# A change to a kernel

A Trainium2 kernel in raw Bass. Each change is traced through the code before it is run; then its result is given, and at the end why.

## The inputs

From the reference program:

~~~python
D_MODEL = 1024
BATCH = 1
SEQ = 256
DEPTH = 2
PLE_DIM = 256
N_EVEN = (DEPTH + 1) // 2
N_ODD = DEPTH // 2
DA_HEADS = 4
DA_HEAD_DIM = 64
DA_V_DIM = 2 * DA_HEAD_DIM
DA_QK_WIDTH = DA_HEADS * 2 * DA_HEAD_DIM
DA_WIDTH = DA_HEADS * DA_V_DIM
ROPE_THETA = 500000.0
ROT_DIM = DA_HEAD_DIM // 4
Q_BLOCK = 128
SC_WIDTH = 512
SC_WIDTH_CONV = 3
EVEN_IN_WIDTH = 3 * DA_QK_WIDTH // 2 * 2 // 2 * 0 + DA_QK_WIDTH * 2 + DA_WIDTH + 3 * SC_WIDTH
GM_WIDTH = D_MODEL
GM_GROUPS = 8
GM_GROUP_CH = GM_WIDTH // GM_GROUPS
GM_CHUNK = 128
D_FF = 2816
N_EXPERTS = 8
TOP_K = 2
MOE_BLOCK = 256
RMS_EPS = 1e-6
LN_EPS = 1e-5
HEAD_DIM = 64
D_MIX = D_MODEL
N_MIXERS = 4
N_GROUP_HEADS = D_MIX // (N_MIXERS * HEAD_DIM)
QB = 128
NEG = -1e30
TINY = 1e-30
BIG = 1e9
SWA_HEADS = N_GROUP_HEADS
SWA_KV_HEADS = 2
SWA_WINDOW = 128
MLA_HEADS = N_GROUP_HEADS
MLA_Q_RANK = 3 * D_MODEL // 16
MLA_KV_RANK = D_MODEL // 8
MLA_NOPE = 64
MLA_ROPE = 32
MLA_V = 64
ROPE_THETA_2 = 10000.0
NSA_CMP_LEN = 32
def setup_inputs(seed=0):
    out = dict(first_inputs(seed))
    for name, value in second_inputs(seed + 1).items():
        if name != "x":
            out[name + "_2"] = value
    return out
def setup_inputs(seed=0):
    import zlib
    import numpy as np
    out = dict(_drawn_inputs(seed))
    spreads = {}
    factors = {'ln_ple': 3.44,
     'c_ln_b': 4.944,
     'norm_mix_g_2': 8.0,
     'norm_mlp_g_2': 4.542,
     'b_ada_2': 2.674,
     'swa_sinks_2': 28.112,
     'mla_q_norm_g_2': 8.0,
     'mla_kv_norm_g_2': 8.0,
     'nsa_cmp_pos_k_2': 8.0,
     'nsa_cmp_pos_v_2': 31.15,
     'nsa_cmp_k_w1_2': 4.334,
     'nsa_cmp_k_w2_2': 4.198,
     'final_norm_g_2': 8.293}
    for name, (base, spread) in spreads.items():
        noise = np.random.default_rng([zlib.crc32(name.encode()), seed]).standard_normal(out[name].shape)
        drawn = base * np.exp(spread * noise) if base else spread * noise
        out[name] = jnp.asarray(drawn.astype(out[name].dtype))
    for name, factor in factors.items():
        out[name] = (out[name] * factor).astype(out[name].dtype)
    return out
~~~

## The kernel

This version passes the check below. Parts that the changes do not touch are left out, as marked.

~~~python
import math
from contextlib import ExitStack
import numpy as np
import concourse.bass as bass
from concourse import mybir
F32 = mybir.dt.float32
F32R = mybir.dt.float32r
I32 = mybir.dt.int32
U32 = mybir.dt.uint32
ALU = mybir.AluOpType
ACT = mybir.ActivationFunctionType
AX = mybir.AxisListType
P = 128
D = 1024
S = 256
KT = D // P
QB = S // P
BANK = 512
# ... lines 19 to 26 left out
F2 = 4 * D
# ... lines 28 to 42 left out
IN_BANK = (0, 1, 2, 3, 2, 3, 2)
# ... lines 44 to 55 left out
W_PLE1 = W_MOE + 3 * J1 * NE
W_BLK = W_PLE1 + 5
B_IN, B_V, B_SMALL, B_CMP, B_OUT, B_MLP = 0, 3, 9, 10, 12, 16
# ... lines 59 to 65 stand in the diff
    host, put = None, 0
    for n in range(SLOTS):
        if n in hosts:
            host, first, put = hosts[n], n, 0
        if host is not None:
            l, count = host
            due = ADA_SLOTS * max(0, n - first - 2) // (count - 3)
            order += [("ada", ADA_SLOTS * l + a) for a in range(put, due)]
            put = due
            if n == first + count - 1:
                assert put == ADA_SLOTS
# ... lines 77 to 79 left out
ORDER = stream_order()
PLACE = {what: q for q, what in enumerate(ORDER)}
def ada_before(n):
    q = PLACE["work", n]
    out = []
    while q and ORDER[q - 1][0] == "ada":
# ... lines 86 to 91 left out
    held, before = {}, []
# ... lines 93 to 115 left out
COLS = {}
_at = 0
for _n, _w in [("gain", 80), ("subln", 1), ("conv", 12), ("invf", 1), ("bs", 8), ("router", 64),
               ("iota", 8), ("c", 8), ("bada", 64), ("mlag", 6), ("pos", 64), ("nsac", 2 * NCMP), ("ident", P),
# ... lines 120 to 140 left out
GROUP_BASE = [0, 4, 16]
def swiglu_up(j):
    return 3 * j if j else 1
# ... lines 144 to 151 stand in the diff
        def sem(name):
            return ctx.enter_context(nc.semaphore(name))
        ps = ctx.enter_context(nc.psum_tensor("ps", [P, 8, BANK], F32))
# ... lines 155 to 157 left out
        x_hi = sb("x_hi", [P, KT, S], F32R)
        x_lo = sb("x_lo", [P, KT, S], F32R)
        h_hi = sb("h_hi", [P, 2, BANK], F32R)
        h_lo = sb("h_lo", [P, 2, BANK], F32R)
        resid = sb("resid", [P, QB, D])
        xT = sb("xT", [P, KT, S])
        rows = sb("rows", [P, QB, D])
        ff = sb("ff", [P, 3, BANK])
        arena = sb("arena", [P, 8192])
        grow = sb("grow", [P, 2, D])
        con = sb("con", [P, NCOLS])
        ones = sb("ones", [P, P])
        stat = sb("stat", [P, 16])
        neghalf = sb("neghalf", [P, 8])
# ... lines 172 to 177 stand in the diff
        sink = sb("sink", [P, 2, 4])
        sub8 = sb("sub8", [P, 1])
# ... lines 180 to 195 left out
        def col(name, a=0, n=None):
            lo, hi = COLS[name]
            return con[:, lo + a:(lo + a + n if n is not None else hi)]
        ident = col("ident")
        zqk = arena[:, 0:2048].rearrange("p (t s) -> p t s", s=S)
        zbch = arena[:, 2048:5120].rearrange("p (t s) -> p t s", s=S)
        v1 = arena[:, 5120:6144].rearrange("p (b n) -> p b n", b=QB)
        cos0, sin0 = arena[:, 6144:6400], arena[:, 6400:6656]
        ang, turns = arena[:, 6656:6912], arena[:, 6912:7168]
        u_rows = arena[:, 0:2048].rearrange("p (b n) -> p b n", b=QB)
        v_rows = arena[:, 2048:4096].rearrange("p (b n) -> p b n", b=QB)
        ln_g, ln_b = arena[:, 4096:5120], arena[:, 5120:6144]
        ws = arena[:, 6144:7168].rearrange("p (g t) -> p g t", g=8)
        moe_gain = ln_b
        sel = arena[:, 0:256].rearrange("p (b c) -> p b c", b=QB)
        selg = arena[:, 256:512].rearrange("p (b c) -> p b c", b=QB)
        selT = arena[:, 512:768].rearrange("p (b s) -> p b s", b=QB)
        y_rows = arena[:, 1024:2048]
        act_rows = arena[:, 2048:2560].rearrange("p (q n) -> p q n", q=2)
        hid_rows = arena[:, 2560:3072].rearrange("p (q n) -> p q n", q=2)
        zT = arena[:, 0:NT * S].rearrange("p (t s) -> p t s", s=S)
        v2 = arena[:, 4608:5632].rearrange("p (b n) -> p b n", b=QB)
        qm = arena[:, 5632:6656].rearrange("p (h s) -> p h s", h=4)
        km = arena[:, 6656:7680].rearrange("p (h s) -> p h s", h=4)
        vm = arena[:, 7680:8192].rearrange("p (b n) -> p b n", b=QB)
        blk_hi, blk_lo = (v[:, 2:4, :].rearrange("p a s -> p (a s)").rearrange("p (v l n) -> p v l n", v=2, n=16)
                          for v in (x_hi, x_lo))
        lat_hi, lat_lo = (v[:, :, :].rearrange("p q n -> p (q n)")[:, 0:3 * S].rearrange("p (v s) -> p v s", v=3)
# ... lines 224 to 231 stand in the diff
        score = nc.alloc_sbuf_tensor_at("score", [P, 2, 4, S + 1], F32, offset=score_at)
        w_hi3 = nc.alloc_sbuf_tensor_at("w_hi3", [P, HALF], F32R, offset=score_at)
        w_lo3 = nc.alloc_sbuf_tensor_at("w_lo3", [P, HALF], F32R, offset=score_at + 4 * HALF)
        y_hi = nc.alloc_sbuf_tensor_at("y_hi", [P, D], F32R, offset=top_at)
        y_lo = nc.alloc_sbuf_tensor_at("y_lo", [P, D], F32R, offset=top_at + 4 * D)
# ... lines 237 to 290 left out
        catT_hi = sem("catT_hi")
        catT_kept = sem("catT_kept")
# ... lines 293 to 299 stand in the diff
        resid_ready = sem("resid_ready")
        act_ready = sem("act_ready")
# ... lines 302 to 375 left out
        def _(sp):
            sp.dma_start(resid[:, :, :], x_in.rearrange("(b p) n -> p b n", p=P)).then_inc(resid_in, 16)
            def refill(start, end):
                for q in range(start, end):
                    if q >= RING:
                        kind, n = ORDER[q - RING]
                        sp.wait_ge({"work": lo_ready, "ada": folded}[kind], 2 * (n + 1))
                    sp.dma_start(ring[:, q % RING, :], stream[q]).then_inc(landed[q % RING], 16)
            after_moe = PLACE["work", W_PLE1]
            refill(0, after_moe)
            with sp.If(overflowing(sp)):
                sp.wait_ge(lo_ready, 2 * W_PLE1)
                for i, n in enumerate(slots_by_expert()):
                    if i >= RING:
                        sp.wait_ge(more_lo, 2 * (i + 1 - RING))
                    sp.dma_start(ring[:, i % RING, :], stream[PLACE["work", n]]).then_inc(more_landed[i % RING], 16)
# ... lines 392 to 398 left out
        def _(pe):
# ... lines 400 to 411 left out
            def rowsT(k):
                def turn(t, f):
                    at = ps[:, 4 + f // 2, (f % 2) * S + t * P:(f % 2) * S + (t + 1) * P]
                    c = slice(f * P, (f + 1) * P)
                    return pe.transpose(at, (resid if k == 6 else rows)[:, t, c], ident)
                def scaled(n):
                    pe.wait_ge(rows_scaled, 3 * k + n)
                if k in (1, 4, 6, 7, 9):
                    keep_warm(18, 2)
                scaled(1)
                for f in range(4):
                    turn(0, f)
                scaled(2)
                for f in range(KT):
                    if f == 4:
                        for late in range(4, KT):
                            turn(0, late)
                        scaled(3)
                    last = turn(1, f)
                    if f % 2:
                        last.then_inc(rowsT_ready, 1)
                if k != 4:
                    unsplit[0] = KT * NORM_AT[k]
# ... lines 435 to 507 left out
            def attention_parts(layer):
# ... lines 509 to 553 left out
                def mix(i):
# ... lines 555 to 560 left out
                    elif i >= 2:
# ... lines 562 to 565 left out
                    for u in range(4):
                        o = head_of(kind, u)
                        for kb in range(nkb):
# ... lines 569 to 571 left out
                            elif kind == "swa":
                                v = v2[:, kb, (o // 2) * 64:(o // 2) * 64 + 64]
                            elif kind == "nsas":
                                v = v2[:, kb, 128:192]
                            elif kind == "nsaw":
                                v = v2[:, kb, 192:256]
                            elif kind == "moba":
                                v = v2[:, kb, 256 + o * 64:256 + o * 64 + 64]
                            elif kind == "mla":
# ... lines 581 to 599 left out
            def up(n, banks, j, ready):
                if j >= 2:
                    pe.wait_ge(hid_ready, ready(j - 2))
                for s, b in enumerate(banks):
# ... lines 604 to 613 left out
            def swiglu(n0):
# ... lines 615 to 617 left out
                for j in range(J1 + 1):
                    if j < J1:
                        up(n, [2 * (j % 2), 2 * (j % 2) + 1], j, ready)
                        n += 2
# ... lines 622 to 637 stand in the diff
            rowsT(0)
            tiles(W_QK, 4, 0, True)
            def rotations():
                pe.wait_ge(projT_kept, 4)
                pe.wait_ge(tables_in, 16)
                for t in range(8):
                    last = pe.matmul(ps[:, 4 + t // 2, (t % 2) * S:(t % 2 + 1) * S], col("rot0"), zqk[:, t, :],
# ... lines 645 to 673 left out
            rowsT(1)
# ... lines 675 to 678 left out
                last_rows(2 * (n0 + 4), [[v[:, 0, k * S:(k + 1) * S] for v in (h_hi, h_lo)] for k in range(2)], 4, True)
            pe.wait_ge(folded, 2 * ADA_SLOTS)
            ada_gates((0, 1, 2, 3))
# ... lines 682 to 692 stand in the diff
                pe.wait_ge(vn_ready, t + 1)
                for half in range(2):
# ... lines 695 to 711 left out
            for t in range(QB):
                for k in range(5, KT):
                    if t == 0:
                        w.append(half_slot(u0 + k, 1))
                    if (t, k) == (1, KT - 1):
                        gated_transposes(0)
                    row_part(w[k - 5], t, (x_hi[:, k, :], x_lo[:, k, :]), 4, False, k == KT - 1)
# ... lines 719 to 738 left out
            last_rows(c0 + 5, [(x_hi[:, k, :], x_lo[:, k, :]) for k in range(5, KT)], 4, False)
            rowsT(4)
            keep_warm(4, 2)
            pe.wait_ge(gained, GAINED_AT[4] + 4)
            for t in range(QB):
                for k in range(KT):
                    last = pe.matmul(ps[:, 0, t * 8:(t + 1) * 8], xT[:, k, t * P:(t + 1) * P],
                                     col("router", k * 8, 8), start=k == 0, stop=k == KT - 1)
# ... lines 747 to 749 left out
            pe.matmul(ps[:, 1, 0:8], col("before"), member[:, 0, :], start=True, stop=True)
            pe.matmul(ps[:, 1, 8:16], col("before"), member[:, 1, :], start=True, stop=False)
            pe.matmul(ps[:, 1, 8:16], ones[:, :], member[:, 0, :], start=False, stop=True)
            for t in range(QB):
                last = pe.matmul(ps[:, 1, 16:24], ones[:, :], member[:, t, :], start=t == 0, stop=t == 1)
# ... lines 755 to 832 left out
            def expert(w, turn_, x):
# ... lines 834 to 839 left out
                def up(i, b, k0):
                    for h in range(2):
                        m = weights(2 * i + h, 2)
                        for k in range(2):
                            kk = k0 + 2 * h + k
                            last = product(ps[:, b, :], [v[:, kk, 0:P] for v in (x_hi, x_lo)],
                                           [v[:, k, :] for v in m], kk == 0, kk == KT - 1)
# ... lines 847 to 853 left out
                def down(i, j):
                    pe.wait_ge(w.hidT_lo, e(J1, j + 1))
                    for kk in range(2):
                        m = weights(2 * i + kk, 1)
                        for h in range(2):
                            last = product(ps[:, 4 + h, :], [v[:, j % 2, kk * P:(kk + 1) * P] for v in (h_hi, h_lo)],
                                           [v[:, 0, h * BANK:(h + 1) * BANK] for v in m],
# ... lines 861 to 883 left out
                for t in range(QB):
                    for h in range(2):
                        last = pe.matmul(ps[:, (4, 2)[t] + h, :], selT[:, t, :], y_rows[:, h * BANK:(h + 1) * BANK],
# ... lines 887 to 897 left out
            rowsT(5)
            ple(1, W_PLE1)
            for l in range(2):
                n0 = W_BLK + l * B_ALL
                if l == 0:
# ... lines 903 to 912 stand in the diff
                        if i == 0 and t >= 4:
                            pe.wait_ge(projT_kept, job0 + t - 1)
                        feature_tile(2 * (n0 + IN_AT[t]) + i, IN_BANK[t], i)
# ... lines 916 to 922 stand in the diff
                    pe.wait_ge(gates_kept, 8)
                value_rows(n0 + B_V)
                pe.wait_ge(squares_ready, l + 1)
                pe.matmul(ps[:, 6, 0:S], ones[:, :], scratch[:, 0:S], start=True, stop=True)
                for k, r in enumerate((P, 64)):
                    last = pe.matmul(ps[:, 6, S:2 * S], ones[0:r, :], scratch[0:r, (k + 1) * S:(k + 2) * S],
                                     start=k == 0, stop=k == 1)
                last.then_inc(latsum_ready, 1)
# ... lines 931 to 938 stand in the diff
                    w = half_slot(uq, 2)
                    pe.wait_ge(projT_kept, job0 + IN_SLOTS)
# ... lines 941 to 955 left out
                def mla_values():
# ... lines 957 to 963 left out
                    pe.matmul(ps[:, 3, 0:S], col("rotm"), zT[:, T_REST, :], start=True, stop=True)\
                        .then_inc(mlarot_ready, 1)
                def mla_rotations():
                    pe.wait_ge(mlaheads_kept, 3 * l + 3)
                    pe.wait_ge(kpe_taken, l + 1)
                    for h in range(4):
                        last = pe.matmul(ps[:, 2 + h // 2, (h % 2) * S:(h % 2 + 1) * S], col("rotm"), qm[:, h, :],
# ... lines 971 to 988 left out
                def compressed_heads():
                    pe.wait_ge(cmpact_ready, 2 * l + 2)
                    pe.matmul(ps[:, 7, 32:32 + NCMP], col("cmpw2", 192 * l, P), hidc[:, 0, 0:NCMP],
                              start=True, stop=True)
                    pe.matmul(ps[0:NCMP, 7, 64:128], hidc[:, 1, 0:NCMP], col("cmpw2", 192 * l + P, 64),
# ... lines 994 to 1024 left out
                rowsT(7 + 2 * l)
# ... lines 1026 to 1037 left out
        def _(dve):
# ... lines 1039 to 1043 left out
            split_at, split_end = [0], [2 * W_PLE1]
            def fold(slot):
                l, q = slot // ADA_SLOTS, PLACE["ada", slot]
# ... lines 1047 to 1064 stand in the diff
                    if m % 2 == 0:
                        for slot in ada_before(m // 2):
                            fold(slot)
# ... lines 1068 to 1077 left out
            def split(hi, lo, src):
                link(dve.tensor_copy(hi, src))
                return dve.tensor_tensor(lo, src, hi.bitcast(F32), ALU.subtract)
            roots = [0]
            def root(src, n, scale, eps):
                dve.tensor_scalar(stat[:, 0:n], src, scale, eps, ALU.mult, ALU.add).then_inc(root_asked, 1)
# ... lines 1084 to 1088 left out
            def ask_root(k, t):
                if k == 6:
                    sum_of_squares(6, 2 * t + 2)
                    m, q = stat[:, 2 * t:2 * t + 1], stat[:, 2 * t + 1:2 * t + 2]
                    dve.tensor_scalar(m, stat[:, 8 + 2 * t:9 + 2 * t], 1.0 / D, RMS_EPS, ALU.mult, ALU.add)
                    link(dve.tensor_scalar(q, stat[:, 9 + 2 * t:10 + 2 * t], 1.0 / D, None, ALU.mult))
                    ins = dve.scalar_tensor_tensor(out=q, in0=m, scalar=RMS_EPS, in1=q, op0=ALU.mult, op1=ALU.add)
                elif t == 0:
                    if SQUARES[k] == 2:
                        link(dve.tensor_tensor_reduce(out=rows[:, 0, :], in0=resid[:, 0, :], in1=resid[:, 0, :],
                                                      scale=1.0, scalar=0.0, op0=ALU.mult, op1=ALU.add,
                                                      accum_out=stat[:, 8:9]))
                    else:
                        sum_of_squares(k, 1)
                    ins = dve.tensor_scalar(stat[:, 0:1], stat[:, 8:9], 1.0 / D, RMS_EPS, ALU.mult, ALU.add)
                else:
                    sum_of_squares(k, SQUARES[k] - 1)
                    link(dve.tensor_scalar(stat[:, 1:2], stat[:, 9:10], 1.0 / D, RMS_EPS, ALU.mult, ALU.add))
                    sum_of_squares(k, SQUARES[k])
                    ins = dve.scalar_tensor_tensor(out=stat[:, 1:2], in0=stat[:, 10:11], scalar=1.0 / D,
# ... lines 1109 to 1113 left out
            def scale(k, t):
# ... lines 1115 to 1118 left out
                else:
                    r = stat[:, 2 * t + 1:2 * t + 2] if k == 6 else stat[:, t:t + 1]
                    src, dst = (rows, resid) if k == 6 else (resid, rows)
                    if k == 4:
                        dve.wait_ge(moe_gain_in, 16)
                        for c in (slice(0, BANK), slice(BANK, D)):
# ... lines 1125 to 1129 left out
                    for c in [slice(0, D)] if t == 0 else [slice(0, BANK), slice(BANK, D)]:
                        dve.tensor_scalar(dst[:, t, c], src[:, t, c], r, None, ALU.mult).then_inc(rows_scaled, 1)
            def norm(k, gain, shift=None, next_half=None, before=None, between=None, early=False):
# ... lines 1133 to 1138 left out
                scale(k, 1)
# ... lines 1140 to 1154 left out
                for f in range(KT):
                    for ahead_ in turns.get(f, ()):
                        modulate(ahead_)
                    dve.wait_ge(normed_hi, KT * NORM_AT[k] + (f + 1 if shift is not None else f // 2 * 2 + 2))
# ... lines 1159 to 1172 left out
            def add_branch(k, end, gate=None, first_half=0):
                split_to(2 * end)
                branches[0] += 1
                for t in range(QB):
# ... lines 1177 to 1180 left out
                    src = bank(4 + 2 * t, 2)
                    if gate is not None:
                        link(dve.tensor_tensor(rows[:, t, :], src, gate, ALU.mult))
                        src = rows[:, t, :]
                    soon = gate is None or first_half
                    if t == 0:
                        dve.tensor_tensor(resid[:, t, :], resid[:, t, :], src, ALU.add).then_inc(resid_ready, 2)
# ... lines 1188 to 1197 left out
            def attention_parts(layer):
                groups = attention_groups(layer)
                base = GROUP_BASE[0 if layer is None else layer + 1]
                def soften(i):
# ... lines 1202 to 1204 left out
                    src = bank(score_bank(layer, g, i), 2).rearrange("p (u k) -> p u k", u=4)[:, :, 0:kw]
                    sc = score[:, g % 2, :, 0:kw]
                    m = soft[:, g % 4, 0, :]
                    scale = 96.0 ** -0.5 if kind == "mla" else 0.125
# ... lines 1209 to 1226 left out
                    if kind == "nsac":
                        dve.tensor_scalar(m, m, GUARD, -scale, ALU.max, ALU.mult).then_inc(max_ready, 1)
                    else:
                        dve.tensor_scalar(m, m, -scale, None, ALU.mult).then_inc(max_ready, 1)
                def finish(i):
# ... lines 1232 to 1238 left out
                    src = ps[:, mix_bank(layer, g), 0:4 * w].rearrange("p (u n) -> p u n", u=4)
                    if kind == "diff":
# ... lines 1241 to 1243 left out
                        link_kept(dve.tensor_tensor(tmp, src, bc(coef, P), ALU.mult), g)
# ... lines 1245 to 1248 left out
                    if kind.startswith("nsa"):
# ... lines 1250 to 1254 left out
                        if kind == "nsas":
                            link_kept(dve.tensor_tensor(dst, src, bc(coef, 64), ALU.mult), g)
                        else:
                            tmp = ff[:, 2, 0:256].rearrange("p (u n) -> p u n", u=4)
                            link_kept(dve.tensor_tensor(tmp, src, bc(coef, 64), ALU.mult), g)
# ... lines 1260 to 1264 left out
                    else:
                        dve.wait_ge(mixed_ready, g + 1)
                        link_kept(dve.tensor_tensor(dst, src, bc(rden, 64), ALU.mult), g)
# ... lines 1268 to 1307 left out
            def keep_cat(count, before, gain=None):
                for n in range(count):
# ... lines 1310 to 1312 left out
                    src = ps[:, 4 + 2 * t + h, :].rearrange("p (f s) -> p f s", f=4)
                    hi = x_hi[at].bitcast(F32)
                    if gain is None:
                        ins = dve.tensor_tensor(x_lo[at], src, hi, ALU.subtract)
                    else:
                        ins = dve.scalar_tensor_tensor(out=x_lo[at], in0=src, scalar=gain, in1=hi,
# ... lines 1319 to 1327 stand in the diff
                dve.scalar_tensor_tensor(out=modg[:, i, :], in0=ada[:, 16 * i + 8:16 * i + 16], scalar=1.0,
                                         in1=gain(6 + 2 * l + i), op0=ALU.add, op1=ALU.mult).then_inc(modg_ready, 1)
                dve.wait_ge(modg_ready, 2 * l + i + 1)
            dve.memset(ones[:, :], 1.0).then_inc(consts_made, 1)
# ... lines 1332 to 1335 left out
            scale(0, 0)
# ... lines 1337 to 1340 left out
            link(dve.tensor_scalar(ang, ang, col("invf"), None, ALU.mult))
# ... lines 1342 to 1356 left out
            for i in range(2):
                link(dve.tensor_tensor_reduce(out=rows[:, 0, 0:64], in0=lamv[:, 128 * i:128 * i + 64],
                                              in1=lamv[:, 128 * i + 64:128 * i + 128], scale=1.0, scalar=0.0,
                                              op0=ALU.mult, op1=ALU.add, accum_out=lam[:, i:i + 1]))
            dve.memset(lam[:, 4:8], 1.0).then_inc(lam_asked, 1)
            split_to(2 * W_V + PAIRS)
            dve.wait_ge(lam_exp, 1)
            link(dve.tensor_tensor(lam[:, 0:1], lam[:, 3:4], lam[:, 2:3], ALU.subtract))
            link(dve.tensor_scalar(lam[:, 0:1], lam[:, 0:1], -LAMBDA_INIT, None, ALU.add))
            for i in (6, 7):
                dve.tensor_copy(lam[:, i:i + 1], lam[:, 0:1])
            link(dve.tensor_scalar(sub8[:, :], col("subln"), 1.0 - LAMBDA_INIT, None, ALU.mult))
# ... lines 1369 to 1389 left out
            def gate_branch(j):
# ... lines 1391 to 1393 left out
                for i in range(2 * j, 2 * j + 2):
                    ins = dve.tensor_scalar(zh[:, i, :], zc[:, i, :], col("conv", 3 * i + 2, 1), None, ALU.mult)
                link(ins)
            def convolve(j):
                for tap in (1, 0):
                    lag = 2 - tap
                    for i in range(2 * j, 2 * j + 2):
                        ins = dve.scalar_tensor_tensor(out=zh[:, i, lag:S], in0=zc[:, i, 0:S - lag],
                                                       scalar=col("conv", 3 * i + tap, 1), in1=zh[:, i, lag:S],
# ... lines 1403 to 1451 left out
            def split_ple(layer):
                split(h_hi[:, 0, :], h_lo[:, 0, :], col("ple", 2 * S * layer, 2 * S)).then_inc(ple_split, 1)
# ... lines 1454 to 1681 left out
            for l in range(2):
# ... lines 1683 to 1700 left out
                dve.tensor_tensor(scratch[:, 0:3 * S], arena[:, T_CKV * S:(T_CKV + 3) * S],
                                  arena[:, T_CKV * S:(T_CKV + 3) * S], ALU.mult).then_inc(squares_ready, 1)
# ... lines 1703 to 1777 left out
        def _(act):
# ... lines 1779 to 1795 left out
            def square(src, junk, n):
                act.activation(junk, src, ACT.Square, accum_out=stat[:, n:n + 1]).then_inc(squared, 1)
            def square_rows(k, splits=None):
                added = 4 * (k - 1)
                halves = [slice(h * BANK, (h + 1) * BANK) for h in range(2)]
# ... lines 1801 to 1819 left out
            def norm_hi(k, splits=None, between=None):
# ... lines 1821 to 1826 left out
                def modulate(f):
                    i = (k - 6) % 2
                    act.activation(xT[:, f, :], tile_(f), ACT.Identity, scale=modg[:, i, f:f + 1],
                                   bias=ada[:, 16 * i + f:16 * i + f + 1]).then_inc(modulated, 1)
# ... lines 1831 to 1845 left out
            act.dma_start(con[:, 0:FIRST_COLS], consts[:, 0:FIRST_COLS]).then_inc(consts_in, 16)
            act.dma_start(posi[:, :], pos.partition_broadcast(P)).then_inc(params_in, 16)
            act.dma_start(lamv[:, :], lam_in.partition_broadcast(P)).then_inc(params_in, 16)
            for l in range(2):
                act.dma_start(sink[:, l, :], sinks[l].partition_broadcast(P)).then_inc(params_in, 16)
            act.dma_start(con[:, FIRST_COLS:NCOLS], consts[:, FIRST_COLS:NCOLS]).then_inc(tables_in, 16)
            act.wait_ge(consts_in, 16)
            act.activation(csilu[:, :], col("c"), ACT.Silu).then_inc(csilu_ready, 1)
# ... lines 1854 to 1858 left out
            def keep_input(n0, s):
                slots_done(n0 + IN_AT[s] + 1)
                src = ps[:, IN_BANK[s], :].rearrange("p (a s) -> p a s", a=2)
# ... lines 1862 to 1870 left out
            def attention_parts(layer):
                groups = attention_groups(layer)
                base = GROUP_BASE[0 if layer is None else layer + 1]
                def exps(i):
# ... lines 1875 to 1878 left out
                    for u in range(4):
                        o = head_of(kind, u)
                        sc = score[:, g % 2, u, 0:kw]
                        ins = act.activation(sc, sc, ACT.Exp, bias=soft[:, g % 4, 0, u:u + 1],
                                             scale=96.0 ** -0.5 if kind == "mla" else 0.125,
                                             accum_out=soft[:, g % 4, 1, o:o + 1])
# ... lines 1885 to 1902 left out
            def keep_heads(gain):
                for t in range(QB):
                    act.wait_ge(catT_ready, t + 1)
                    act.activation(h_hi[:, :, :].rearrange("p a (b s) -> p (a b) s", b=2)[:, :, t * P:(t + 1) * P],
                                   ps[:, 4 + 2 * t, :].rearrange("p (f s) -> p f s", f=4),
                                   ACT.Copy, scale=gain).then_inc(catT_hi, 1)
            def keep_cat(count, before, gain=None):
                for n in range(count):
                    act.wait_ge(catT_ready, before + n + 1)
                    t, half = (n, 0) if count == 2 else (n // 2, n % 2)
                    act.activation(x_hi[:, 4 * half:4 * half + 4, t * P:(t + 1) * P],
                                   ps[:, 4 + 2 * t + half, :].rearrange("p (f s) -> p f s", f=4),
                                   ACT.Copy, scale=1.0 if gain is None else gain).then_inc(catT_hi, 1)
# ... lines 1916 to 1926 left out
            act.activation(lam[:, 2:4], lam[:, 0:2], ACT.Exp).then_inc(lam_exp, 1)
# ... lines 1928 to 1946 left out
            keep_gate_tile(5)
            act.wait_ge(bias_clear, 1)
# ... lines 1949 to 1956 stand in the diff
                    act.activation(rows[:, b // 2, (b % 2) * BANK:(b % 2 + 1) * BANK], ps[:, b, :], ACT.Sigmoid)\
                        .then_inc(ple_gated, 1)
            def keep_gates(l, banks):
                for n in range(4):
                    act.wait_ge(gates_summed, 4 * l + n + 1)
                    act.activation(grow[:, n // 2, n % 2 * BANK:(n % 2 + 1) * BANK], ps[:, banks[n], :], ACT.Copy)\
                        .then_inc(gates_kept, 1)
            split_to(2 * W_PLE0 + 1)
            norm_hi(2, 2 * W_PLE0 + PAIRS, lambda: keep_gates(0, (0, 1, 2, 3)))
# ... lines 1966 to 1972 stand in the diff
            def gelu(dst, b0, t):
                for half in range(2):
                    act.activation(dst[:, t, half * BANK:(half + 1) * BANK], ps[:, b0 + 2 * t + half, :], ACT.Gelu)\
# ... lines 1976 to 1992 left out
            act.wait_ge(half_done, u0 + KT)
            gelu(u_rows, 4, 1)
            split_to(reach(u0 + KT))
            act.wait_ge(vn_ready, 2)
            act.dma_start(moe_gain, ln_rows[2].partition_broadcast(P)).then_inc(moe_gain_in, 16)
# ... lines 1998 to 2013 left out
            def keep_y(e):
                slots_done(down_slot(e * J1 + J1 - 1) + 1)
                for h in range(2):
                    act.activation(y_hi[:, h * BANK:(h + 1) * BANK], ps[:, 4 + h, :], ACT.Copy).then_inc(moe.y_kept, 1)
            def moe_step(s):
# ... lines 2019 to 2026 left out
                act.activation(act_rows[:, s % 2, :], ps[:, s % 2, 0:256], ACT.Silu).then_inc(moe.act_ready, 1)
# ... lines 2028 to 2038 left out
            def expert(w, turn, x, at):
                def e(per, plus):
                    return turn * (2 * per) + (x * per + plus)
                def ahead(halves):
                    for m in range(at[0], min(x * EH + halves + PAIRS, BODY)):
# ... lines 2044 to 2051 left out
                def done(halves):
                    ahead(halves)
                    act.wait_ge(w.done, turn * BODY + (2 * w.first + x * EH + halves))
# ... lines 2055 to 2059 left out
                for j in range(J1):
# ... lines 2061 to 2064 left out
                    act.activation(act_rows[:, j % 2, :], ps[:, j % 2, 0:256], ACT.Silu).then_inc(w.act_ready, 1)
# ... lines 2066 to 2085 left out
            act.dma_start(ln_g, fin_row[0].partition_broadcast(P)).then_inc(fin_in, 16)
# ... lines 2087 to 2089 left out
            for l in range(2):
# ... lines 2091 to 2148 left out
                norm_hi(7 + 2 * l, 2 * (n0 + B_MLP) + PAIRS)
                if l == 1:
                    act.dma_start(ln_g, fin_row[1].partition_broadcast(P)).then_inc(fin_in, 16)
# ... lines 2152 to 2159 stand in the diff
        def _(pool):
            pool.memset(neghalf[:, :], -0.5).then_inc(pool_step, 1)
            pool.wait_ge(pool_step, 1)
# ... lines 2163 to 2174 left out
            pool.memset(acc_gates, 0.0).then_inc(bias_clear, 1)
# ... lines 2176 to 2185 left out
            pool.memset(acc_gates, 0.0).then_inc(bias_clear, 1)
            for k in (7, 8, 9, 10):
                norm_roots()
def row_tiles(w, k):
    n = w.shape[-1]
    return np.ascontiguousarray(w.reshape(k, P, n).transpose(1, 0, 2)).reshape(P, k * n)
def tile_slots(w):
    return [np.concatenate([row_tiles(w[:, j + a:j + a + P], KT) for a in (0, P)], 1)
# ... lines 2194 to 2211 left out
def lay_out(i):
    f = np.float32
    slots = []
    w = np.asarray(i["a_w_in"])[0]
# ... lines 2216 to 2220 left out
    slots += row_slots(np.asarray(i["a_w_out"])[0])
    slots += swiglu_slots(*(np.asarray(i[n])[0] for n in ("ffn_w1", "ffn_w3", "ffn_w2")), tile_slots)
    pg, pp = np.asarray(i["ple_gate"]), np.asarray(i["ple_proj"])
    slots += row_slots(pg[0]) + row_slots(pp[0])
    w = np.asarray(i["c_w_in"])[0]
    slots += row_slots(w[:, 1024:2048]) + row_slots(w[:, 0:1024])
    slots += row_slots(np.asarray(i["c_w_out"])[0])
    m1, m3, m2 = (np.asarray(i[n])[0] for n in ("moe_w1", "moe_w3", "moe_w2"))
# ... lines 2229 to 2234 left out
        slots += [downs[s - 1]] if s >= 1 else []
    slots += row_slots(pg[1]) + row_slots(pp[1])
# ... lines 2237 to 2243 stand in the diff
        at = 0
        for name, n in (("swaq", 256), ("swak", 128), ("swav", 128), ("cq", 192), ("ckv", 128), ("kpe", 32),
# ... lines 2246 to 2249 left out
        def pad(n):
            return np.zeros((D, n), f)
# ... lines 2252 to 2258 left out
        uq = np.asarray(i["mla_w_uq_2"])[l].reshape(192, 4, 96)
        uqp = np.zeros((256, 4, 128), f)
        uqp[0:192, :, 0:96] = uq
        ukv = np.asarray(i["mla_w_ukv_2"])[l].reshape(128, 4, 128)
# ... lines 2263 to 2268 left out
        for n in ("nsa_cmp_k_w1_2", "nsa_cmp_v_w1_2"):
            slots.append(row_tiles(np.asarray(i[n])[l], 16))
        slots += row_slots(np.asarray(i["w_out_2"])[l])
        a, b = tile_slots(np.asarray(i["w_up_2"])[l]), row_slots(np.asarray(i["w_down_2"])[l])
# ... lines 2273 to 2278 left out
    stream = np.stack([{"work": slots, "ada": ada}[kind][n] for kind, n in ORDER])
    del slots, ada
    def colvec(v):
        return np.asarray(v).reshape(-1, P).T
    con = {}
    lm, lf, lp = (np.asarray(i[n]) for n in ("ln_mix", "ln_ffn", "ln_ple"))
    nm, nl = np.asarray(i["norm_mix_g_2"]), np.asarray(i["norm_mlp_g_2"])
    con["gain"] = np.concatenate([colvec(v) for v in (lm[0], lf[0], lp[0], lm[1], lf[1], lp[1], nm[0], nl[0],
                                                      nm[1], nl[1])], 1)
    con["subln"] = colvec(np.asarray(i["a_subln"])[0])
    con["conv"] = np.asarray(i["a_conv_w"])[0].reshape(4, P, 3).transpose(1, 0, 2).reshape(P, 12)
# ... lines 2290 to 2295 left out
    con["bs"] = np.asarray(i["c_b_s"])[0].T
    con["router"] = row_tiles(np.asarray(i["router_w"])[0], KT)
    con["iota"] = np.tile(np.arange(8, dtype=f), (P, 1))
    con["c"] = colvec(np.asarray(i["c_2"])[0])
    ba = np.asarray(i["b_ada_2"])
    con["bada"] = np.concatenate([colvec(ba[l, n * D:(n + 1) * D]) for l in range(2) for n in (0, 1, 3, 4)], 1)
    ck2, cv2 = np.asarray(i["nsa_cmp_k_w2_2"]), np.asarray(i["nsa_cmp_v_w2_2"])
    con["cmpw2"] = np.concatenate([v for l in range(2) for v in (ck2[l], ck2[l], cv2[l])], 1)
    qg, kg = np.asarray(i["mla_q_norm_g_2"]), np.asarray(i["mla_kv_norm_g_2"])
# ... lines 2305 to 2310 left out
    con["pos"] = np.concatenate([np.asarray(i[n])[l].reshape(16, P).T for l in range(2)
# ... lines 2312 to 2317 left out
    con["before"] = np.triu(np.ones((P, P), f), 1)
# ... lines 2319 to 2330 left out
    cosm, sinm = np.ones((P, S), f), np.zeros((P, S), f)
    for r in (64, 80):
        cosm[r:r + 16] = np.cos(ang).T
        sinm[r:r + 16] = np.sin(ang).T
# ... lines 2335 to 2341 left out
    p = np.asarray(i["p"])
    con["ple"] = np.concatenate([row_tiles(np.ascontiguousarray(p[l, 0].T), 2) for l in range(2)], 1)
    consts = np.concatenate([con[n] for n in COLS], 1)
    assert consts.shape == (P, NCOLS), consts.shape
    return {
        "stream": stream,
# ... lines 2348 to 2353 stand in the diff
        "sinks": np.ascontiguousarray(np.asarray(i["swa_sinks_2"])),
        "bada_rows": np.ascontiguousarray(np.concatenate([ba[:, 2 * D:3 * D], ba[:, 5 * D:6 * D]], 1)),
        "fin_row": np.stack([np.asarray(i["final_norm"]), np.asarray(i["final_norm_g_2"])]),
    }
def kernel(**inputs):
# ... lines 2359 to 2364 left out
    out = nc.dram_tensor("out", (S, D), F32, kind="ExternalOutput").ap()
    build(nc, aps, out)
    r = run_bass_kernel_spmd(nc, [{f"in_{n}": a for n, a in arrays.items()}], core_ids=[0])
    return r.results[0]["out"].reshape(1, S, D)
~~~

## The check

Each version is built for the chip and then run in the instruction-level simulator with its race detector on. The run must end, and the outputs must be finite and agree with the reference within bounds. A version can fail by a data race, a semaphore race, a deadlock, NaN or inf, wrong values, a read of memory that it has not written, or a refusal by the build. The simulator fills memory that was never written with NaN and refuses most reads of bytes that still belong to an earlier tile.

## Change 1, to the kernel above

~~~diff
--- before.py
+++ after.py
@@ -59,7 +59,7 @@
 B_ALL = B_MLP + 2 * J2
 SLOTS = W_BLK + 2 * B_ALL
 ADA_SLOTS = 24
-COLUMN_BANK = ((3, 3), (2, 3))
+COLUMNS = 4 * KT
 def stream_order():
     order = []
     hosts = {W_FFN0: (0, 3 * J1), W_BLK + B_MLP: (1, 2 * J2)}
@@ -144,8 +144,8 @@
 def mlp_up(j):
     return 2 * j - 1 if j else 0
 def build(nc, a, out):
-    stream, consts, pos, lam_in, ln_rows, w_s, sinks, bada_rows, fin_row, x_in = (
-        a[n] for n in ("stream", "consts", "pos", "lam", "ln_rows", "w_s", "sinks", "bada_rows", "fin_row", "x"))
+    stream, consts, pos, c_in_row, lam_in, ln_rows, w_s, sinks, bada_rows, fin_row, x_in = (
+        a[n] for n in ("stream", "consts", "pos", "c", "lam", "ln_rows", "w_s", "sinks", "bada_rows", "fin_row", "x"))
     with ExitStack() as ctx:
         def sb(name, shape, dt=F32):
             return ctx.enter_context(nc.sbuf_tensor(name, shape, dt))
@@ -172,6 +172,7 @@
         soft = sb("soft", [P, 4, 4, 4])
         csilu = sb("csilu", [P, KT])
         ada = sb("ada", [P, 32])
+        ada_sums = sb("ada_sums", [P, 32])
         modg = sb("modg", [P, 2, 8])
         lam = sb("lam", [P, 8])
         lamv = sb("lamv", [P, 4 * 64])
@@ -224,8 +225,10 @@
                           for v in (h_hi, h_lo))
         acth = ff[:, 0:2]
         hidr = ff[:, 0, 0:2 * P].rearrange("p (v n) -> p v n", v=2)
-        acc = arena[:, 2048:8192].rearrange("p (a n) -> p a n", a=6)
+        c_row = arena[:, 2048:3072]
+        dots = arena[:, 3072:5120].rearrange("p (a n) -> p a n", a=2)
         acc_gates = arena[:, 6144:8192]
+        acc = acc_gates.rearrange("p (a n) -> p a n", a=2)
         top_at = (nc.sbuf_usable_end - 2 * 4 * KT * P) // 64 * 64
         score_at = (top_at - 4 * 2 * 4 * (S + 1)) // 64 * 64
         assert nc.sbuf_base <= score_at, (nc.sbuf_base, score_at)
@@ -293,7 +296,8 @@
         ple_split = sem("ple_split")
         bias_clear = sem("bias_clear")
         folded = sem("folded")
-        ada_summed = sem("ada_summed")
+        c_in = sem("c_in")
+        c_ready = sem("c_ready")
         ada_taken = sem("ada_taken")
         gates_summed = sem("gates_summed")
         gates_kept = sem("gates_kept")
@@ -622,16 +626,9 @@
                     if j >= 1:
                         down(n, j - 1, ready, j == 1, j == J1)
                         n += 1
-            def ada_columns(l, p0):
-                for part in (p0, p0 + 1):
-                    for f in range(KT):
-                        c = KT * part + f
-                        last = pe.matmul(ps[:, COLUMN_BANK[l][p0 // 2], c:c + 1], acc[:, part, f * P:(f + 1) * P], ones[:, 0:1],
-                                         start=True, stop=True)
-                last.then_inc(ada_summed, 1)
             def ada_gates(banks):
                 for n in range(4):
-                    pe.matmul(ps[:, banks[n], :], ones[:, :], acc[:, 4 + n // 2, n % 2 * BANK:(n % 2 + 1) * BANK],
+                    pe.matmul(ps[:, banks[n], :], ones[:, :], acc[:, n // 2, n % 2 * BANK:(n % 2 + 1) * BANK],
                               start=True, stop=True).then_inc(gates_summed, 1)
             pe.wait_ge(consts_in, 16)
             pe.wait_ge(consts_made, 1)
@@ -682,11 +679,8 @@
             rowsT(2)
             pe.wait_ge(gates_kept, 4)
             ple(0, W_PLE0)
+            rowsT(3)
             pe.wait_ge(ple_gated, 4)
-            ada_columns(0, 0)
-            ada_columns(0, 2)
-            rowsT(3)
-            pe.wait_ge(ada_taken, 2)
             row_product(W_CIN, 0)
             def spatial(t):
                 pe.wait_ge(ws_masked, 1)
@@ -903,10 +897,7 @@
                     pe.wait_ge(ple_gated, 8)
                     rowsT(6)
                 else:
-                    pe.wait_ge(folded, 4 * ADA_SLOTS)
-                    ada_columns(1, 0)
                     rowsT(8)
-                    pe.wait_ge(ada_taken, 3)
                 job0 = 10 + IN_SLOTS * l
                 def in_tile(t, halves=(0, 1)):
                     for i in halves:
@@ -916,7 +907,7 @@
                 in_tile(0)
                 in_tile(1)
                 if l == 1:
-                    ada_columns(1, 2)
+                    pe.wait_ge(folded, 4 * ADA_SLOTS)
                     ada_gates((4, 5, 6, 7))
                 in_tile(2)
                 if l == 1:
@@ -931,8 +922,6 @@
                 for t in range(QB):
                     last = pe.transpose(ps[:, 7, t * P:(t + 1) * P], zT[:, T_REST, t * P:(t + 1) * P], ident)
                 last.then_inc(gateT_ready, 1)
-                if l == 1:
-                    pe.wait_ge(ada_taken, 4)
                 in_tile(3)
                 uq = 2 * (n0 + B_SMALL)
                 def mla_queries():
@@ -1047,18 +1036,22 @@
                 dve.wait_ge(landed[q % RING], 16 * (q // RING + 1))
                 for h in range(2):
                     i = 2 * (slot % ADA_SLOTS) + h
-                    k, part = i // 6, i % 6
                     src = ring[:, q % RING, h * HALF:(h + 1) * HALF]
-                    c = csilu[:, k:k + 1]
-                    if k == 0 and part < 4:
-                        ins = dve.tensor_scalar(acc[:, part, :], src, c, None, ALU.mult)
+                    if i < COLUMNS:
+                        if i == 0:
+                            dve.wait_ge(c_ready, l + 1)
+                        elif i >= 2:
+                            dve.wait_ge(folded, 2 * ADA_SLOTS * l + i - 1)
+                        ins = dve.tensor_tensor_reduce(out=dots[:, i % 2, :], in0=src, in1=c_row, scale=1.0, scalar=0.0,
+                                                       op0=ALU.mult, op1=ALU.add, accum_out=ada_sums[:, i:i + 1])
                     else:
+                        k, part = (i - COLUMNS) // 2, i % 2
                         if k == 0:
                             dve.wait_ge(bada_in, 16 * (l + 1))
                         else:
-                            dve.wait_ge(folded, 2 * ADA_SLOTS * l + i - 5)
-                        ins = dve.scalar_tensor_tensor(out=acc[:, part, :], in0=src, scalar=c, in1=acc[:, part, :],
-                                                       op0=ALU.mult, op1=ALU.add)
+                            dve.wait_ge(folded, 2 * ADA_SLOTS * l + i - 1)
+                        ins = dve.scalar_tensor_tensor(out=acc[:, part, :], in0=src, scalar=csilu[:, k:k + 1],
+                                                       in1=acc[:, part, :], op0=ALU.mult, op1=ALU.add)
                     ins.then_inc(folded, 1)
             def split_to(m_end):
                 for m in range(split_at[0], min(m_end, split_end[0])):
@@ -1319,9 +1312,9 @@
                                                        op0=ALU.mult, op1=ALU.subtract)
                     ins.then_inc(catT_kept, 1)
             def take_columns(l, i):
-                dve.wait_ge(ada_summed, 2 if l == 0 else 3 + i)
+                dve.wait_ge(folded, 2 * ADA_SLOTS * l + COLUMNS)
                 c = slice(16 * i, 16 * i + 16)
-                dve.tensor_tensor(ada[:, c], ps[:, COLUMN_BANK[l][i], c], col("bada", 32 * l + 16 * i, 16), ALU.add)\
+                dve.tensor_tensor(ada[:, c], ada_sums[:, c], col("bada", 32 * l + 16 * i, 16), ALU.add)\
                     .then_inc(ada_taken, 1)
             def scale_columns(l, i):
                 dve.wait_ge(ada_taken, 2 * l + i + 1)
@@ -1949,8 +1942,16 @@
             act.dma_start(acc_gates[0:1, :], bada_rows[0:1, :]).then_inc(bada_in, 16)
             split_to(2 * (W_OUT0 + 4) + 1)
             norm_hi(1, 2 * (W_OUT0 + 4) + PAIRS)
+            def ask_c():
+                act.dma_start(c_row, c_in_row.partition_broadcast(P)).then_inc(c_in, 16)
+            def activate_c(l):
+                act.wait_ge(c_in, 16 * (l + 1))
+                act.activation(c_row, c_row, ACT.Silu).then_inc(c_ready, 1)
+            ask_c()
             for j in range(J1):
                 activations(j, W_FFN0 + swiglu_up(j) + 1, ACT.Silu, True)
+                if j == 0:
+                    activate_c(0)
             def ple(layer):
                 slots_done((W_PLE0, W_PLE1)[layer] + 4)
                 for b in range(4):
@@ -1966,7 +1967,6 @@
             ple(0)
             split_to(2 * W_CIN + 1)
             norm_hi(3, 2 * W_CIN + PAIRS)
-            act.wait_ge(ada_summed, 2)
             act.dma_start(ln_g, ln_rows[0].partition_broadcast(P)).then_inc(ln_in, 16)
             act.dma_start(ln_b, ln_rows[1].partition_broadcast(P)).then_inc(ln_in, 16)
             act.dma_start(ws, w_s).then_inc(ln_in, 16)
@@ -2152,8 +2152,11 @@
                 if l == 0:
                     act.wait_ge(bias_clear, 2)
                     act.dma_start(acc_gates[0:1, :], bada_rows[1:2, :]).then_inc(bada_in, 16)
+                    ask_c()
                 for j in range(J2):
                     activations(j, n0 + B_MLP + mlp_up(j) + 1, ACT.Relu, False)
+                    if (l, j) == (0, 0):
+                        activate_c(1)
             split_to(2 * SLOTS)
             square_rows(10)
         @block.gpsimd
@@ -2237,7 +2240,8 @@
     ada = []
     for l in range(2):
         w = np.asarray(i["w_ada_2"])[l]
-        halves = [w[P * k:P * (k + 1), D * n:D * (n + 1)] for k in range(KT) for n in (0, 1, 3, 4, 2, 5)]
+        halves = [w[:, D * n + P * f:D * n + P * (f + 1)].T for n in (0, 1, 3, 4) for f in range(KT)]
+        halves += [w[P * k:P * (k + 1), D * n:D * (n + 1)] for k in range(KT) for n in (2, 5)]
         ada += [np.concatenate(halves[n:n + 2], 1) for n in range(0, len(halves), 2)]
         w = np.asarray(i["w_in_2"])[l]
         z = {}
@@ -2348,6 +2352,7 @@
         "x": np.ascontiguousarray(np.asarray(i["x"])[0]),
         "consts": np.ascontiguousarray(consts.astype(f, copy=False)),
         "pos": np.ascontiguousarray(np.asarray(i["positions"])[0]),
+        "c": np.ascontiguousarray(np.asarray(i["c_2"])[0]),
         "lam": np.ascontiguousarray(np.asarray(i["a_lambda"])[0].reshape(-1)),
         "ln_rows": np.stack([np.asarray(i["c_ln_g"])[0], np.asarray(i["c_ln_b"])[0], lf[1]]),
         "w_s": np.ascontiguousarray(np.asarray(i["c_w_s"])[0].transpose(2, 0, 1)),
~~~

### Trace

1. The diff, in order.
- `COLUMN_BANK` goes; `COLUMNS = 4 * KT` = 32.
- `build` takes a new input "c"; SBUF gains `ada_sums` [P, 32], 128 bytes per partition.
- Arena views: `c_row` 2048:3072, `dots` 3072:5120 (two of 1024). `acc` shrinks to two parts over `acc_gates`, 6144:8192.
- Semaphore `ada_summed` goes; `c_in` and `c_ready` arrive.
- PE loses `ada_columns`; `ada_gates` reads `acc[:, n // 2]`.
- PE: `rowsT(3)` now precedes `ple_gated` 4; the `ada_taken` waits go; at l = 1 the `folded` wait moves behind `in_tile(1)`.
- DVE `fold`: 32 dot products, then 16 gate accumulations. `take_columns` reads `ada_sums`.
- ACT: `ask_c`, `activate_c`; the `ada_summed` wait before the `ln_g` DMA goes.
- Host: the ada halves are reordered and transposed; "c" is supplied.

2. Layout of the dots. The host half is `w[:, D*n + P*f : ...].T`, shape [128, 1024], and two make a 2048-column slot. HALF is 1024, since `tile_slots` joins two KT·P blocks. Partition p then holds output column P·f + p over all 1024 inputs. `c_row` holds silu(c) on every partition. The first trip, i = 0, is part 0, f 0; i = 17 is part 2, f 1; i = 31 is part 3, f 7. The accumulator goes to `ada_sums[:, i]`, and the old column was `KT * part + f`, the same number. The `bada` order (0, 1, 3, 4) agrees with the host loop. `scalar=0.0` with op1 add is the form the sum of squares already uses, so each column is overwritten, not accumulated across layers. Operands are SBUF fp32, legal on VectorE.

3. Layout of the gates. There are 8·2 = 16 halves after 32, and 48 in 24 slots, matching ADA_SLOTS. At i = 32, k = 0 and part = 0; i = 33 gives part 1; i = 47 gives k = 7, part 1. `i % 2` equals the host's (2, 5) choice because COLUMNS is even. `acc` part 0 is arena 6144:7168, where the bias DMA puts the first 1024 of the `bada_rows` row. `ada_gates` reads `acc[:, n // 2]`, the bytes that were parts 4 and 5. Values agree.

4. Waits inside `fold`. Dot i reuses `dots[:, i % 2]` from i-2, and the wait is `48*l + i - 1`, the count after fold i-2 (i = 2 waits 1). Gate accumulation i ≥ 34 waits likewise on i-2; i = 32 and 33 wait `bada_in`, whose DMA follows `bias_clear` on ACT. `take_columns` waits `48*l + 32`, after fold 31. Each dot's increment sits on the instruction that writes the accumulator. Closed.

5. Does `c_ready` make a cycle? DVE stops at fold 0 until ACT has run `activate_c(0)`, behind `activations(0)`. That wait names `W_FFN0 + swiglu_up(0) + 1`, the first two work slots. D_FF gives 11 blocks and a host of 33 slots; `due` at n - first = 3 is 24·1//30 = 0 and at 4 is 48//30 = 1. Fold 0 therefore stands no earlier than just before slot first+4, while its DVE predecessors cover the two slots PE needs. The ring is refilled only from older entries, so those slots do not depend on a fold of this layer. At l = 1 the host is 32 slots: 24//29 = 0, 48//29 = 1, the same place, and `activations(0)` needs only slot first. How far ACT's own look-ahead runs in `activations` is left out, but the printed calls use PAIRS halves beyond the current slot. No cycle appears.

6. Who used `c_row`'s bytes before the DMA? At l = 0 they are `zbch`, written by ACT and read by DVE for the convolution. `ask_c` follows `norm_hi(1)`, which consumes transposes of rows scaled by DVE after the output product was added; the branch inputs are consumed before that. At l = 1 they are `zT`; `ask_c` follows `norm_hi(7)` and `bias_clear` 2, behind the attention output. The Trainium skill says a DMA's full increment means the data has landed, and `c_in` 16, then 32, is awaited before the in-place Silu. The second DMA starts long after the first wait, so the counts are unambiguous.

7. The removed `ada_summed` wait before `ln_g` (4096:5120, over `dots`), `ln_b` and `ws` (6144:7168, over `acc`). ACT has run `keep_gates(0, ...)`, which waits `gates_summed` 4. Those matmuls followed `folded` 48, hence every fold and read of `acc`. The DMAs, and the later `v_rows` over `c_row`, are ordered.

8. `rowsT(3)` ahead of `ple_gated`. It writes banks 4 to 7; the sigmoids read banks 0 to 3. It waits `rows_scaled`, which follows DVE's use of the PLE result, and k = 3 issues no `keep_warm`. `row_product(W_CIN, 0)` still comes after `ple_gated` 4. No column sums occupy banks 2 or 3 any more, so the `ada_taken` waits had only that to protect in PSUM.

9. Layer 1 without the early `folded` wait. Could ACT's `keep_input` write `zT` over `c_row` or `dots` while a fold uses them? `take_columns(1, ...)` makes DVE wait for folded 80, covering all dots, before `modg_ready`, which the modulated norm needs before `in_tile(0)` can run. The last gate folds touch 6144:8192; `zT` ends at or below `v2`'s 4608. PE waits 96 before `ada_gates`, and `gates_kept` 8 is still awaited before `value_rows`.

10. Is `ada` overwritten too soon now that PE no longer paces `take_columns(1, 1)`? Its call site is left out. ACT's modulation of norm 7 reads `ada[16:32]`, but DVE's norm loop waits `normed_hi` for each f, so those reads finish before the MLP that hosts layer 1's folds. A call placed before those folds would already have hung under the old chain through `folded` 96. `ada_sums` is safe because `scale_columns` waits `ada_taken`.

11. Weighing. SBUF grows by 128 bytes, with the remaining space not printed. The riskiest access is the `c_row` DMA over old `zbch`/`zT`, closed by its place after `norm_hi(1)` and `norm_hi(7)`; next is the `c_ready` wait, closed by the slot arithmetic. No fault follows from the printed lines, so the forecast is that the version passes.

Verdict before the run: it passes the check (chance of passing: 85 in 100).

### Result

The version passed the check. It also gave the right result on a Trainium2 chip.

## Why change 1 passed

A near version failed with a data race:

~~~text
RaceCondition: Single-core race (core 0)
WRITE(arena) without proper synchronization with prior op WRITE(arena) which is DVE instruction #162, but this WRITE is only synchronized with DVE instructions through #159.
Prior Instruction I-15373 : DVE TENSOR_TENSOR_REDUCE wait:S[c_ready]>=1 out=[dt.float32@arena_set+3072:[[8192, 128], [1, 1024]], dt.float32@ada_sums_set:[[32, 128], [1, 1]]] in=[dt.float32@ring_set+4096:[[12288, 128], [1, 1024]], dt.float32@arena_set+2048:[[8192, 128], [1, 1024]], 0, 1] isa_opcode=174 verify=True op_name=TENSOR_TENSOR_REDUCE rd1_en=True subdim=0 shape=CustomDveShape.TTSS imm2=0.0 row=1 perf_max=0 stateful=False 
[cut]
~~~

From that version to this one:

~~~diff
--- before.py
+++ after.py
@@ -226,5 +226,6 @@
         acth = ff[:, 0:2]
         hidr = ff[:, 0, 0:2 * P].rearrange("p (v n) -> p v n", v=2)
-        c_row, dots = arena[:, 2048:3072], arena[:, 3072:4096]
+        c_row = arena[:, 2048:3072]
+        dots = arena[:, 3072:5120].rearrange("p (a n) -> p a n", a=2)
         acc_gates = arena[:, 6144:8192]
         acc = acc_gates.rearrange("p (a n) -> p a n", a=2)
@@ -1040,5 +1041,7 @@
                         if i == 0:
                             dve.wait_ge(c_ready, l + 1)
-                        ins = dve.tensor_tensor_reduce(out=dots, in0=src, in1=c_row, scale=1.0, scalar=0.0,
+                        elif i >= 2:
+                            dve.wait_ge(folded, 2 * ADA_SLOTS * l + i - 1)
+                        ins = dve.tensor_tensor_reduce(out=dots[:, i % 2, :], in0=src, in1=c_row, scale=1.0, scalar=0.0,
                                                        op0=ALU.mult, op1=ALU.add, accum_out=ada_sums[:, i:i + 1])
                     else:
~~~

The riskiest new access is the discarded product of the dot reductions. Only `accum_out=ada_sums[:, i:i + 1]` is used, but each instruction also writes 1024 elements of `arena`, one reduction after another.

In the near version every dot wrote the same `dots` at 3072:4096, with no wait on `folded` between them. The message names a `TENSOR_TENSOR_REDUCE` waiting on `c_ready` and writing `arena_set+3072`: that is `i == 0`. The later write is not named; likely it is dot 1. It was ordered only through DVE instruction #159, while the prior write is #162. The rule comes from the message: two writes of the same bytes need proper synchronization, and their shared queue did not supply it here.

Here `dots[:, i % 2, :]` puts dots 0 and 1 at 3072:4096 and 4096:5120. Dot 2 returns to the first half behind `dve.wait_ge(folded, 2 * ADA_SLOTS * l + i - 1)`, a count of 1 at l = 0, so fold 0 has completed. Dot 31 waits for 30, which covers fold 29. At l = 1 dot 2 waits for 49.

Nothing printed reads `dots`, so the near version's overlap would probably not alter a value; no chip run of it is shown.

The trace in hindsight. The forecast was right. Step 4 decided it: dot i reuses the half of i-2, "i = 2 waits 1", so two dots that write the same bytes are ordered; in the near version they were not. No step's conclusion is false here. Step 10 overstates one range: ACT's `modulate` for k = 7 takes its bias from `ada[:, 16:24]`, and columns 24 to 31 are read on DVE by `scale_columns`. Step 11 names the `c_row` DMA as the riskiest access and leaves the `dots` writes out of its ranking. Step 9 rested on left-out lines: the size `NT` behind "`zT` ends at or below `v2`'s 4608", and the norm's order after `modg_ready`. It also left unsaid that `dots` overlaps `v2` from 4608 to 5120; the `gates_kept` 8 wait before `value_rows` covers that. Step 10 inferred the unprinted call site of `take_columns(1, 1)`, and step 5 left ACT's look-ahead open. The pass settles these doubts for the checked run.

To carry over. When a reduction replaces another computation and its full-size product is thrown away, treat that product as a write: find which earlier instruction last wrote those bytes and which wait covers it, even on the same VectorE queue.
